# A change to a kernel

A Trainium2 kernel in raw Bass. Each change is traced through the code before it is run; then its result is given, and at the end why.

## The inputs

From the reference program:

~~~python
D_MODEL = 1024
BATCH = 1
SEQ = 1024
DEPTH = 2
N_META = 16
HEAD_DIM = 64
RWKV_HEADS = 8
RWKV_WIDTH = RWKV_HEADS * HEAD_DIM
DECAY_LORA = 64
ICLR_LORA = 64
GATE_LORA = 160
GN_EPS = 64e-5
MLA_HEADS = 8
QK_NOPE_DIM = 64
QK_ROPE_DIM = 32
V_HEAD_DIM = 64
Q_LORA_RANK = 256
KV_LORA_RANK = 256
ROPE_THETA = 10000.0
ATTN_BLOCK = 128
MLA_WIDTH = MLA_HEADS * V_HEAD_DIM
D_FF = 2816
CONV_WIDTH = 3
N_BRANCHES = 2
RWKV_COLS = 3 * RWKV_WIDTH + DECAY_LORA + ICLR_LORA + GATE_LORA
MLA_COLS = Q_LORA_RANK + KV_LORA_RANK + QK_ROPE_DIM
GATE_COLS = N_BRANCHES * D_MODEL
IN_COLS = RWKV_COLS + MLA_COLS + GATE_COLS
DEEPNORM_ALPHA = float((2 * DEPTH) ** 0.25)
DEEPNORM_BETA = float((8 * DEPTH) ** -0.25)
LN_EPS = 1e-5
RMS_EPS = 1e-6
kernel_name = "hybrid_rwkv7_mla_convffn_deepnorm"
~~~

The reference program's inputs, by name, type and shape:

~~~text
x: float32 [1, 1024, 1024]
meta_tokens: float32 [16, 1024]
ln_in_g: float32 [1024]
ln_in_b: float32 [1024]
w_in: float32 [2, 1024, 4416]
mu_shift: float32 [2, 1824]
w0: float32 [2, 512]
w_lora_up: float32 [2, 64, 512]
a0: float32 [2, 512]
a_lora_up: float32 [2, 64, 512]
g_lora_up: float32 [2, 160, 512]
k_k: float32 [2, 512]
k_a: float32 [2, 512]
r_k: float32 [2, 8, 64]
lnx_g: float32 [2, 512]
lnx_b: float32 [2, 512]
q_norm_g: float32 [2, 256]
w_uq: float32 [2, 256, 768]
kv_norm_g: float32 [2, 256]
w_uk: float32 [2, 256, 512]
w_uv: float32 [2, 256, 512]
w_proj_rwkv: float32 [2, 512, 1024]
w_proj_mla: float32 [2, 512, 1024]
w_out: float32 [2, 1024, 1024]
ln1_g: float32 [2, 1024]
ln1_b: float32 [2, 1024]
w_up: float32 [2, 1024, 5632]
conv_w: float32 [2, 3, 5632]
conv_b: float32 [2, 5632]
w_down: float32 [2, 2816, 1024]
ln2_g: float32 [2, 1024]
ln2_b: float32 [2, 1024]
~~~

## The kernel

This version passes the check below. Parts that the changes do not touch are left out, as marked.

~~~python
import itertools
import math
from contextlib import ExitStack
import concourse.bass as bass
from concourse import mybir
F32 = mybir.dt.float32
F32R = mybir.dt.float32r
ACT = mybir.ActivationFunctionType
ALU = mybir.AluOpType
AX = mybir.AxisListType
P = 128
DM = 1024
SEQ = 1024
META = 16
T = SEQ + META
# ... lines 16 to 18 left out
NW = 348
TP = NB * NW
CH = 104
NC = T // CH
HEADS = 8
BLK = 128
# ... lines 25 to 32 left out
HD = 64
RW = HEADS * HD
RT = RW // P
DECAY_LORA, ICLR_LORA, GATE_LORA = 64, 64, 160
G1 = GATE_LORA - P
# ... lines 38 to 40 left out
NOPE, ROPE = 64, 32
# ... lines 42 to 70 left out
    def __init__(self, sem, credit=0, step=1):
        self.sem, self.credit, self.step = sem, credit, step
    def of(self, n):
        return n * self.step + self.credit * self.step
    def give(self, eng):
        eng.sem_inc(self.sem, self.credit * self.step)
class Steps:
    def __init__(self, sem, names):
        self.sem, self.names, self.per, self.at = sem, list(names), len(names), 0
        assert len(set(self.names)) == self.per, self.names
    def give(self, eng):
        eng.sem_inc(self.sem, self.per)
    def did(self, ins, name):
        assert self.names[self.at] == name, (self.names[self.at], name)
        self.at = (self.at + 1) % self.per
        ins.then_inc(self.sem, 1)
    def of(self, i, name, back=0):
        value = i * self.per + (1 - back) * self.per + self.names.index(name) + 1
        assert not isinstance(value, int) or value > 0, (i, name, back)
        return value
class Phase:
    FIRST = 180
    LATE = 3
    def __init__(self, nc, *names):
        self.nc, self.names = nc, names
    def __enter__(self):
        self.stack = ExitStack()
        self.sems = [self.stack.enter_context(self.nc.semaphore(n, num=self.FIRST + i)) for i, n in enumerate(self.names)]
        self.block_cm = self.nc.Block()
        self.block = self.block_cm.__enter__()
        return self.block, self.sems
    def __exit__(self, *e):
        self.block_cm.__exit__(*e)
        nums = sorted(s.num for s in self.sems)
        assert nums == list(range(nums[0], nums[0] + len(nums)))
        self.nc.all_engine_barrier(sems_to_clear=range(nums[0], nums[-1] + 1))
        self.stack.close()
def build(nc, a, out):
    ds = bass.ds
    cursor = [0]
    def place(name, shape, dt, at):
        n = 4
        for s in shape[1:]:
            n *= s
        t = nc.alloc_sbuf_tensor_at(name, shape, dt, offset=at)
        cursor[0] = at + (n + 31) // 32 * 32
        return t
    def after(name, shape, dt=F32):
        return place(name, shape, dt, cursor[0])
    cursor[0] = 16512
# ... lines 121 to 123 left out
    w_at = cursor[0]
# ... lines 125 to 138 left out
    base = cursor[0]
# ... lines 140 to 163 left out
    def nrange(n):
        return slice(n * NW, (n + 1) * NW)
    def product(bank, kt, lhs_hi, lhs_lo, rhs_hi, rhs_lo, ready=None):
        last = None
# ... lines 168 to 191 left out
        for _ in range(n):
            nc.tensor.matmul(psum[0:CH, bank, 0:4 * CH], ident[0:CH, 0:CH], pair_mask[:, :], start=True, stop=True)
    def product32(bank, pairs):
        last = None
# ... lines 196 to 236 left out
    cursor[0] = base + 4 * (TP + 1) + 12
# ... lines 238 to 273 left out
    with Phase(nc, "const_loaded", "inv_loaded", "act_steps", "dve_steps", "pool_steps", "pe_tr", "pe_rows", "rows_loaded", "first0_in", "first1_in", "ident_in", "first_up", "diag_zero", "diag_in",
# ... lines 275 to 282 left out
        def _(sp):
# ... lines 284 to 292 left out
            for n in range(DEPTH):
# ... lines 294 to 306 left out
                sp.dma_start(vrow[n][0][14:15, ROPE:ROPE + G1], a["mu_shift"][n, 14 * P:RCOLS].rearrange("(a n) -> a n", a=1)).then_inc(rows_loaded, 16)
# ... lines 308 to 397 left out
        def _(pool):
            pools.give(pool)
            def split_first(u, slot):
                pool.wait_ge(first_in[u % 2], 16 * (u // 2 + 1))
                pools.did(nc.gpsimd.tensor_tensor(w_hi3[slot][:, :], w_raw[u % 2][:, :], consts[:, 4:5].broadcast_to([P, 1024]), ALU.mult), f"whi{u}")
                pool.wait_ge(pools.sem, pools.of(0, f"whi{u}"))
                pools.did(nc.gpsimd.tensor_tensor(w_lo3[slot][:, :], w_raw[u % 2][:, :], w_hi3[slot][:, :], ALU.subtract), f"wlo{u}")
            def low_first(u):
                pool.wait_ge(acts.sem, acts.of(0, f"whi{u}"))
                pools.did(nc.gpsimd.tensor_tensor(w_lo3[u][:, :], w_raw[u][:, :], w_hi3[u][:, :], ALU.subtract), f"wlo{u}")
            pool.wait_ge(dves.sem, dves.of(0, "const4"))
            low_first(0)
            for g, chunks in enumerate(in_groups):
                c0, n = chunks[0], len(chunks)
                for k in range(KD):
                    pool.wait_ge(acts.sem, acts.of(0, f"hi{g}_{k}"))
                    pools.did(nc.gpsimd.tensor_tensor(h_lo[:, k, c0 * CH:(c0 + n) * CH], hst[(g * KD + k) % 4][:, 0:n * CH],
                                                      h_hi[:, k, c0 * CH:(c0 + n) * CH], ALU.subtract), f"lo{g}_{k}")
                    if (g, k) == (0, 1):
                        low_first(1)
                if g == 0:
                    split_first(2, 2)
# ... lines 420 to 481 left out
    def landing(name, l, n):
        return landings.enter_context(nc.semaphore(f"{name}{l}", num=Phase.FIRST - 1 - Phase.LATE * l - n))
# ... lines 484 to 486 left out
    def layer(l):
        w_in_v = a["w_in"][l].rearrange("(k p) n -> p k n", p=P)
        vecs = vecs_of[l]
        cursor[0] = base
        gd1 = after("gd1", [P, TP + 1])
        gd0_at = cursor[0]
        gd0 = after("gd0", [P, TP])
        lora_x = after("lora_x", [P, TP])
        rwkv_base = cursor[0]
# ... lines 496 to 523 left out
        cursor[0] = qn_at
# ... lines 525 to 531 left out
        cursor[0] = pair_at
# ... lines 533 to 543 left out
        cursor[0] = early_at
# ... lines 545 to 555 left out
        with Phase(nc, "raw0_loaded", "raw1_loaded", "hi_done", "split", "used", "act_steps", "dve_steps", "pe_tile",
# ... lines 557 to 570 left out
            def _(sp):
# ... lines 572 to 606 left out
                for i in range(2):
                    sp.wait_ge(u_dves.sem, u_dves.of(0, f"rr{i}"))
                    for e in range(4):
                        sp.dma_start(q_d[4 * i + e, NOPE:QK, :], rot[0][e * ROPE:(e + 1) * ROPE, :]).then_inc(stored_r, 16)
# ... lines 611 to 636 left out
            def _(pool):
                for n in range(2):
                    nc.gpsimd.tensor_tensor(w_hi[n][:, :], w_raw[1 - n][:, :], consts[:, 4:5].broadcast_to([P, 1024]), ALU.mult).then_inc(hi_done, 1)
                    pool.wait_ge(hi_done, n + 1)
                    nc.gpsimd.tensor_tensor(w_lo[n][:, :], w_raw[1 - n][:, :], w_hi[n][:, :], ALU.subtract).then_inc(split, 1)
                nc.gpsimd.memset(nm[0][:, :, :].bitcast(F32), 0.0).then_inc(early_done, 1)
                pool.wait_ge(early_done, 1)
                pool.wait_ge(split, 2)
                pool.wait_ge(used, 3)
                pool.wait_ge(mla_w, 16 * 10)
                flat = "p k n -> p (k n)"
                for kind, i in split_order:
                    if kind == "w":
                        hi, raw, lo = (x[i][:, :, :].rearrange(flat) for x in (up_hi, up_w, up_lo))
                        width = LT * up_w[i].shape[2]
                        nc.gpsimd.tensor_tensor(hi, raw, consts[:, 4:5].broadcast_to([P, width]), ALU.mult).then_inc(up_high, 1)
                        pool.wait_ge(up_high, i + 1)
                        nc.gpsimd.tensor_tensor(lo, raw, hi, ALU.subtract).then_inc(up_low, 1)
                    else:
                        pool.wait_ge(lat_high, i + 1)
                        nc.gpsimd.tensor_tensor(lat_lo[:, i, :], latent[:, i, :], lat_hi[i // LT][:, i % LT, :], ALU.subtract).then_inc(up_low, 1)
                for e in range(2):
                    for x, (raw, hi) in enumerate(((k_raw0[e], k_hi0[e]), (q_raw0[e], q_hi0[e]))):
                        if e and x:
                            continue
                        pool.wait_ge(early_hi[e], 2)
                        nc.gpsimd.tensor_tensor((k_lo0, q_lo0)[x][e][:, :], raw[:, :], hi[0:QK, :], ALU.subtract).then_inc(early_lo, 1)
            @block.tensor
            def _(pe):
# ... lines 666 to 674 left out
                pe.wait_ge(acts.sem, acts.of(0, "sq0"))
                tile(2, 2)
                pe.wait_ge(acts.sem, acts.of(0, "sq1"))
                squares(3, 0)
                keep_warm(7, 2)
                pe.wait_ge(acts.sem, acts.of(0, "sq2"))
# ... lines 681 to 683 left out
                pe.wait_ge(acts.sem, acts.of(0, "sq3"))
# ... lines 685 to 687 left out
                for n, (kind, i) in enumerate(tiles):
                    if n == 0:
                        pe.wait_ge(acts.sem, acts.of(0, "gd1"))
# ... lines 691 to 731 left out
            def _(act):
# ... lines 733 to 744 left out
                def rms(t, n, name, bias):
                    act.wait_ge(pe_tile, n)
                    if n == 2:
                        act.wait_ge(dves.sem, dves.of(0, "n1"))
# ... lines 749 to 751 left out
                def high(n):
                    act.wait_ge(dves.sem, dves.of(0, f"n{n}"))
                    nc.scalar.activation(lat_hi[n // LT][:, n % LT, :], latent[:, n, :], ACT.Copy).then_inc(lat_high, 1)
# ... lines 755 to 774 left out
                for e in range(2):
                    act.wait_ge(pair_in[e], 32)
                    for dst, raw in ((q_hi0[e], q_raw0[e]), (k_hi0[e], k_raw0[e])):
                        nc.scalar.activation(dst[0:QK, :], raw[:, :], ACT.Copy).then_inc(early_hi[e], 1)
# ... lines 779 to 831 left out
        cursor[0] = rwkv_base
# ... lines 833 to 837 left out
        cursor[0] = ident_at + 512
# ... lines 839 to 845 left out
        cursor[0] = raw1_at + 4 * row_bytes
# ... lines 847 to 931 left out
        with Phase(nc, "pe_steps", "act_steps", "dve_steps", "pool_steps", "qk00_in", "qk01_in", "qk10_in", "qk11_in", "v0_in", "v1_in", "y0_out",
# ... lines 933 to 960 left out
            def _(sp):
# ... lines 962 to 969 left out
                def load_values(g):
                    if g >= 2:
                        sp.wait_ge(pes.sem, pes.of(0, f"O{PS * (g - 1) - 1}"))
                    cols = slice(g * P, (g + 1) * P)
                    full = (NKB - 1) * BLK
                    sp.dma_start(vh[g % 2][:, 0:NKB - 1, :], v_rows[0:full, cols].rearrange("(b p) d -> p b d", p=BLK)).then_inc(v_in[g % 2], 16)
                    sp.dma_start(vh[g % 2][0:T - full, NKB - 1, :], v_rows[full:T, cols]).then_inc(v_in[g % 2], 16)
# ... lines 977 to 984 left out
                for u in range(2):
                    sp.dma_start(kview(KD)(w_raw[u]), w_in_v[:, :, 3 * RW + u * P:3 * RW + (u + 1) * P]).then_inc(next_in, 16)
# ... lines 987 to 997 left out
            def _(pool):
# ... lines 999 to 1026 left out
                for n in range(NS):
# ... lines 1028 to 1030 left out
                    if quarter_at(n):
                        u, q = quarter_at(n)
                        cols = slice(256 * q, 256 * q + 256)
                        pool.wait_ge(next_in, 32)
                        nc.gpsimd.tensor_tensor(w_hi[u][:, cols], w_raw[u][:, cols], consts[:, 4:5].broadcast_to([P, 256]), ALU.mult).then_inc(next_hi, 1)
                        pool.wait_ge(next_hi, 4 * u + q + 1)
                        nc.gpsimd.tensor_tensor(w_lo[u][:, cols], w_raw[u][:, cols], w_hi[u][:, cols], ALU.subtract).then_inc(next_lo, 1)
# ... lines 1038 to 1042 left out
            def _(pe):
# ... lines 1044 to 1071 left out
                def scores(n, e):
# ... lines 1073 to 1082 left out
                    keys, cols = slice(c * BLK, c * BLK + kb), slice(q0, q0 + w)
# ... lines 1084 to 1139 left out
            def _(act):
# ... lines 1141 to 1160 left out
                for n in range(NS):
# ... lines 1162 to 1168 left out
                    if s in HALF_AT and g + 1 < RT:
# ... lines 1170 to 1173 left out
                        for h in range(2):
                            cols = slice(h * TP // 2, (h + 1) * TP // 2)
# ... lines 1176 to 1219 left out
        cursor[0] = rwkv_base
# ... lines 1221 to 1227 left out
        cursor[0] = rwkv_base
# ... lines 1229 to 1297 left out
            def _(pool):
                def weight_sums(k):
                    b = k % 2
                    a11, a21, a12, a22 = (wsum[b][:, q, :] for q in range(4))
                    pool.wait_ge(wsum_in[b], 64 * (k // 2 + 1))
                    sums.did(nc.gpsimd.tensor_tensor(a22, a21, a22, ALU.add), f"s1_{k}")
                    pool.wait_ge(sums.sem, sums.of(0, f"s1_{k}"))
                    sums.did(nc.gpsimd.tensor_tensor(a21, a11, a21, ALU.subtract), f"s3_{k}")
                    pool.wait_ge(sums.sem, sums.of(0, f"s3_{k}"))
                    sums.did(nc.gpsimd.tensor_tensor(a11, a22, a11, ALU.subtract), f"s2_{k}")
                    pool.wait_ge(sums.sem, sums.of(0, f"s2_{k}"))
                    sums.did(nc.gpsimd.tensor_tensor(a12, a12, a11, ALU.subtract), f"s4_{k}")
                used.give(pool)
                sums.give(pool)
                pool.sem_inc(hi_done.sem, 2)
                for u in range(nt):
                    split_unit(pool, u + 2, u % 2, u // 2 + 1, loaded, hi_done, split, (used.sem, used.of(u + 1)))
                    if u < KF:
                        weight_sums(u)
                pool.wait_ge(first_in[0], 16)
                pool.wait_ge(used.sem, used.of(nt + 1))
                split_next(pool, 0, first_hi, first_lo)
            @block.tensor
            def _(pe):
                def tile(u, s):
                    pe.wait_ge(split.sem, split.of(u + 1))
                    product(pset[s], KD, wtile(w_hi[s], KD), wtile(w_lo[s], KD), hk(h_hi), hk(h_lo)).then_inc(used.sem, 1)
                pe.sem_inc(used.sem, 1)
                tile(1, 1)
                with pe.Fori(0, nt // 2) as i:
                    for s in range(2):
                        pe.wait_ge(apre.sem, apre.of(0, ("raw_a", "raw_b")[s]))
                        pe.wait_ge(acts.sem, acts.of(i, f"raw{s}", 1))
                        tile(i * 2 + (2 + s), s)
                pe.wait_ge(lora_in, 32)
                pe.wait_ge(apre.sem, apre.of(0, "tanh"))
                for s in range(2):
                    rows = slice(s * DECAY_LORA, P if s else DECAY_LORA)
                    pe.wait_ge(acts.sem, acts.of(nt // 2 - 1, f"raw{s}"))
                    product32(pset[s], [(w_l[rows, :], lora_x[rows, :])]).then_inc(lora_up, 1)
                keep_warm(7, 3)
                pe.wait_ge(lora_up, 2)
            @block.scalar
            def _(act):
                apre.give(act)
                acts.give(act)
                for s in range(2):
                    outs[s].give(act)
                for s in range(2):
                    act.wait_ge(used.sem, used.of(s + 1))
                    act.wait_ge(dpre.sem, dpre.of(0, "pad1"))
                    apre.did(nc.scalar.activation(chunks3(raw_p[s][:, 1:TP + 1]), pset[s], ACT.Copy), ("raw_a", "raw_b")[s])
                act.wait_ge(dpre.sem, dpre.of(0, "m_c"))
                apre.did(nc.scalar.activation(lora_x[0:DECAY_LORA, :], lora_x[0:DECAY_LORA, :], ACT.Tanh), "tanh")
                apre.did(nc.scalar.activation(gd0[:, :], gd0[:, :], ACT.Sigmoid), "sg0")
                apre.did(nc.scalar.activation(gd1[ROPE:ROPE + G1, 1:TP + 1], gd1[ROPE:ROPE + G1, 1:TP + 1], ACT.Sigmoid), "sg1")
                with act.Fori(0, nt // 2) as i:
                    for s in range(2):
                        act.wait_ge(used.sem, used.of(i * 2 + (3 + s)))
                        act.wait_ge(dves.sem, dves.of(i, f"m{s}", 1))
                        acts.did(nc.scalar.activation(chunks3(raw_p[s][:, 1:TP + 1]), pset[s], ACT.Copy), f"raw{s}")
                        act.wait_ge(dves.sem, dves.of(i, f"m{s}"))
                        act.dma_start(rkv_d[i * 2 + s], mixed_p[s][:, :]).then_inc(outs[s].sem, 16)
                act.wait_ge(outs[0].sem, outs[0].of(nt // 2))
            @block.vector
            def _(dve):
                dpre.give(dve)
                dves.give(dve)
                def shift(raw, d, dst, m, rows, names, me, d_done):
                    me.did(nc.vector.tensor_tensor(d[rows, :], raw[rows, 0:TP], raw[rows, 1:TP + 1], ALU.subtract), names[0])
                    dve.wait_ge(me.sem, d_done)
                    me.did(nc.vector.scalar_tensor_tensor(dst, d[rows, :], m, raw[rows, 1:TP + 1], ALU.mult, ALU.add), names[1])
                for s in range(2):
                    dpre.did(nc.vector.memset(raw_p[s][:, 0:1], 0.0), f"pad{s}")
                for s, dst in enumerate((lora_x, gd0)):
                    n = "ab"[s]
                    dve.wait_ge(apre.sem, apre.of(0, "raw_" + n))
                    shift(raw_p[s], diff[s], dst[:, :], vecs[:, 12 + s:13 + s], slice(0, P), ("d_" + n, "m_" + n), dpre, dpre.of(0, "d_" + n))
                rows = slice(ROPE, ROPE + G1)
                shift(gd1, diff2, gd1[rows, 1:TP + 1], vecs[rows, 14:15], rows, ("d_c", "m_c"), dpre, dpre.of(0, "d_c"))
                dve.wait_ge(dpre.sem, dpre.of(0, "m_c"))
                with dve.Fori(0, nt // 2) as i:
                    for s in range(2):
                        dve.wait_ge(dves.sem, dves.of(i, f"m{s}", 1))
                        dves.did(nc.vector.tensor_copy(mu[s][:, :], vecs[:, ds(i * 2 + s, 1)]), f"mu{s}")
                        dve.wait_ge(acts.sem, acts.of(i, f"raw{s}"))
                        dve.wait_ge(outs[s].sem, outs[s].of(i))
                        shift(raw_p[s], diff[s], mixed_p[s][:, :], mu[s][:, :], slice(0, P), (f"d{s}", f"m{s}"), dves, dves.of(i, f"d{s}"))
        cursor[0] = gate_end
        gst = [after(f"gst{i}", [P, TP]) for i in range(2)]
        rest_at = cursor[0]
        cursor[0] = rwkv_base
# ... lines 1390 to 1394 left out
        cursor[0] = rest_at
# ... lines 1396 to 1432 left out
        with Phase(nc, "raw0_loaded", "raw1_loaded", "pe_steps", "act_steps", "dve_steps",
# ... lines 1434 to 1630 left out
            def _(dve):
                dves.give(dve)
                nc.vector.memset(mid[:, NC:NC + 1], 0.0).then_inc(mid_pad, 1)
# ... lines 1634 to 1716 left out
        cursor[0] = rwkv_base
        cursor[0] = chunks_end
# ... lines 1719 to 1723 left out
        assert cursor[0] <= 229344 - 4 * RT * NC, cursor[0]
        cursor[0] = w_at
# ... lines 1726 to 1731 left out
        assert cursor[0] <= w_end, cursor[0]
# ... lines 1733 to 1736 left out
        def at_stage(k):
            return [c if 0 <= c < NC else None for c in (k, k + 1, k + 2)]
        pe_n, act_n, dve_n = [], [], []
        for k in range(-2, NC):
# ... lines 1741 to 1743 left out
            pe_n += only(s, "R#") + only(n, "Y#_0") + only(s, "U#") + only(f, "A#_0", "A#_1") + only(n, "X#", "XT#_0")
            pe_n += only(s, "H#") + only(f, "A#_2", "A#_3") + only(n, "Y#_1") + only(s, "O#") + only(f, "A#_4", "A#_5")
            pe_n += only(n, "XT#_1") + only(f, "tr#_0", "tr#_1", "tr#_2", "A#_6", "A#_7", "tr#_3")
# ... lines 1747 to 1754 stand in the diff
            B_AT, B_Y0, B_Y1, B_X, B_XT, B_S0, B_S1 = 0, 2, 3, 4, 5, 6, 7
            TRB = (2, 4, 3, 2)
            @block.sync
            def _(sp):
                for c in range(2):
                    sp.sem_inc(chunk_in[c], 32)
                def chunk(c):
                    if c >= 3:
                        sp.wait_ge(pes.sem, pes.of(0, f"O{c - 3}"))
                    sp.dma_start(pc[c % 3][:, :, :], prep_d[c]).then_inc(chunk_in[c % 3], 16)
                    sp.dma_start(vc[c % 3][:, :, :], rkv_d[2 * RT:3 * RT, :, c * CH:(c + 1) * CH].rearrange("j p t -> p j t")).then_inc(chunk_in[c % 3], 16)
                for c in range(NC):
                    if c >= 2:
                        chunk(c)
                        sp.wait_ge(dves.sem, dves.of(0, f"xte{c - 2}"))
# ... lines 1770 to 1775 stand in the diff
                pes.give(pe)
                def in_halves(bank, cols, lhs, rhs_, start=True, stop=True, shared=False):
                    for rows in (slice(0, HD), slice(HD, CH)):
                        last = mm(psum[rows, bank, cols], lhs[:, rows], rhs_, start=start, stop=stop, skip_group_check=shared)
                    return last
                def wide(h):
                    return slice(h * SB2, (h + 1) * SB2)
                def transposes(c, j):
# ... lines 1784 to 1786 left out
                    if c == 0 and j == 0:
                        pe.wait_ge(centre_done, 1)
# ... lines 1789 to 1792 left out
                def pairs(c, j):
# ... lines 1794 to 1796 left out
                    for e in range(2):
# ... lines 1798 to 1801 left out
                        rows = slice(e * HD, (e + 1) * HD)
# ... lines 1803 to 1833 left out
                def right_sides(c):
                    pe.wait_ge(acts.sem, acts.of(0, f"tok{c}_{RT - 1}"))
                    pe.wait_ge(dves.sem, dves.of(0, f"am{c}_{HEADS - 1}"))
                    if c >= 1:
                        pe.wait_ge(dves.sem, dves.of(0, f"h{c - 1}b1"))
# ... lines 1839 to 1853 left out
                def state_terms(c):
# ... lines 1855 to 1860 left out
                    for j in range(RT):
                        for e in range(2):
                            rows, cols = slice(e * HD, (e + 1) * HD), slice(j * P + e * HD, j * P + (e + 1) * HD)
                            mm(psum[rows, B_S0, cols], t_[:, j, 2 * P + e * HD:2 * P + (e + 1) * HD], t_[:, j, rows], start=(j == 0), stop=False, skip_group_check=True)
                    for j in range(RT):
                        for e in range(2):
                            rows, cols = slice(e * HD, (e + 1) * HD), slice(j * P + e * HD, j * P + (e + 1) * HD)
# ... lines 1868 to 1879 left out
                for k in range(-2, NC):
                    s, n, f = at_stage(k)
                    if k == -1:
                        keep_warm(7, 2)
                        pe.wait_ge(zeros, NZERO)
# ... lines 1885 to 1913 left out
            def _(act):
                acts.give(act)
                for k in range(-2, NC):
                    s, n, f = at_stage(k)
                    if s is not None:
                        act.wait_ge(pes.sem, pes.of(0, f"R{s}"))
                        acts.did(nc.scalar.activation(rhs[:, :, :].rearrange("p h d -> p (h d)"), psum[0:CH, B_S0, :], ACT.Copy), f"rhs{s}")
                        act.wait_ge(pes.sem, pes.of(0, f"U{s}"))
# ... lines 1922 to 1927 stand in the diff
                            acts.did(nc.scalar.activation(tokc[f % 2][:, j, :], psum[0:CH, TRB[j], 0:3 * P], ACT.Copy), f"tok{f}_{j}")
            @block.vector
            def _(dve):
                tt = nc.vector.tensor_tensor
                dves.give(dve)
                nc.vector.scalar_tensor_tensor(centre[:, :], head_ones[:, :], -1.0 / HD, ident[:, :], ALU.mult, ALU.add).then_inc(centre_done, 1)
# ... lines 1934 to 1945 left out
                def wide(bank, rows=CH):
                    return psum[0:rows, bank, 0:HEADS * SB2]
# ... lines 1948 to 1972 left out
                def state_update(c):
                    dve.wait_ge(pes.sem, pes.of(0, f"H{c}"))
                    new = psum[:, B_S0, :].rearrange("p (j d) -> p j d", j=RT)
                    for e in range(2):
                        rows, cols = slice(e * HD, (e + 1) * HD), slice(e * HD, (e + 1) * HD)
                        dves.did(tt(st_bd[rows, :, cols], st_bd[rows, :, cols], new[rows, :, cols], ALU.add), f"h{c}a{e}")
                    for e in range(2):
                        rows, cols = slice(e * HD, (e + 1) * HD), slice(e * HD, (e + 1) * HD)
                        mine(f"h{c}a{e}")
                        dves.did(tt(st_bd[rows, :, cols], st_bd[rows, :, cols], decay[rows, :, c:c + 1].broadcast_to([HD, RT, HD]), ALU.mult), f"h{c}b{e}")
                for k in range(-2, NC):
# ... lines 1984 to 1988 left out
                    if k == -2:
                        nc.vector.memset(ym0[:, :, :], 0.0).then_inc(zeros, 1)
                        nc.vector.memset(st_bd[:, :, :], 0.0).then_inc(zeros, 1)
                        nc.vector.memset(y[:, :, T:TP], 0.0).then_inc(zeros, 1)
                        dve.wait_ge(zeros, NZERO)
# ... lines 1994 to 2005 left out
                    if f is not None:
# ... lines 2007 to 2009 left out
                        if f >= 2:
                            dve.wait_ge(pes.sem, pes.of(0, f"U{f - 2}"))
# ... lines 2012 to 2026 stand in the diff
        bon_in = place("bon_in", [P, RT, TP], F32, mid_at)
        grs = place("grs", [P, RT, TP], F32, mid_at + 4 * RT * TP)
        x_hi = place("x_hi", [P, RT, TP], F32R, TOP)
        x_lo = place("x_lo", [P, RT, TP], F32R, TOP + 4 * RT * TP)
        x_raw = place("x_raw", [P, RT, TP], F32, TOP + 4 * RT * TP)
        cursor[0] = low_at
# ... lines 2033 to 2039 stand in the diff
        low_row = [low_at + ROW * i for i in range(3)]
        tot = place("tot", [P, TP], F32, low_row[2])
# ... lines 2042 to 2045 left out
        cursor[0] = low_row[2] + ROW
        ab = after("ab", [P, KD])
        db = after("db", [P, MF])
        assert cursor[0] <= TOP, (cursor[0], TOP)
        NCONV = 2
        BACK_FIRST, BACK_LAST = (0, 4), (1, 5, 2, 6, 3, 7)
# ... lines 2052 to 2054 left out
        piece_hi_w = place("piece_hi_w", [P, 7, WP], F32R, mid_at)
        piece_lo_w = place("piece_lo_w", [P, 7, WP], F32R, mid_at + 7 * 4 * WP)
        acc_row = mid_at + 14 * 4 * WP
        assert acc_row + ROW <= low_at
        raw_g = place("raw_g", [P, 2, WP], F32, w_at)
        raw_v = place("raw_v", [P, 2, WP], F32, w_at + 4096)
        sum1, sum2, sum4 = (place(f"sum{n}", [P, WP], F32, w_at + 8192 + 2048 * i) for i, n in enumerate((1, 2, 4)))
        w_row = [w_at + 14336 + ROW * i for i in range(2)]
        assert w_row[1] + ROW <= w_end
# ... lines 2064 to 2066 left out
        t_at = {1: (base + TB, base), 2: (base + 2 * TB + 64 + TB, base + 2 * TB + 64), 3: (TOP, TOP + TB), 4: (TOP + 3 * TB, TOP + 2 * TB)}
        assert t_at[2][0] + TB <= mid_at and t_at[4][0] + 2 * ROW <= 229344 and t_at[1][0] + 2 * ROW <= t_at[2][1]
# ... lines 2069 to 2102 left out
        ring_d, _ = pieces("ring_d", 2, TOP + KF * PAIR)
        assert TOP + KF * PAIR + 4 * PAIR <= 229344
        ring_e, _ = pieces("ring_e", 1, low_row[1])
# ... lines 2106 to 2116 left out
        cursor[0] = lsq_end
# ... lines 2118 to 2121 left out
        cursor[0] = lsq_end
# ... lines 2123 to 2126 left out
        class ShiftedNorm:
            def __init__(self, sems, more, g_col, b_col, mean_bank, var_bank):
                self.pe = Steps(sems[0], ["C0", "C1", "C2", "mean", "sums", "var"])
                self.act = Steps(sems[1], [f"cc{b}" for b in range(NB)] + [f"sq{k}" for k in range(KD)] + ["dd", "ln", "rs"] + [f"hi{k}" for k in range(KD)] + more)
# ... lines 2131 to 2138 left out
                self.dve = Steps(sems[2], dve)
# ... lines 2140 to 2233 left out
        class HalfNorm:
            def __init__(self, sems, g_col, b_col, final):
                self.pe = Steps(sems[0], ["e_mean", "e_var", "C", "mean", "sums", "var"])
# ... lines 2237 to 2244 left out
                self.act = Steps(sems[1], act)
# ... lines 2246 to 2259 left out
                self.dve = Steps(sems[2], dve)
# ... lines 2261 to 2597 left out
        with Phase(nc, "m_raw0_loaded", "m_raw1_loaded", "m_hi_done", "m_split", "m_used", "o_steps", "n1_pe", "n1_act", "n1_dve",
                   "raw0_loaded", "raw1_loaded", "hi_done", "split", "early_in", "pe_steps", "act_steps", "dve_steps", "pads", "x_rest_in",
                   "n2_pe", "n2_act", "n2_dve", "next0_in", "next1_in", "next_hi", "next_lo", "ab_done", "pe_down", "dve_down",
                   "g_pe", "g_act", "g_dve", "g_all_in", "y_rest_in", "gate0_in", "gate1_in", "x0_in", "h_summed", "x1_in", "m1_steps", "m_rounded", "next_up", "first_sum", "turned", "stored",
# ... lines 2602 to 2605 left out
            outs = Steps(sm[5], ["r0", "t0", "r1", "t1"])
            n1 = ShiftedNorm(sm[6:9], [f"acc{k}" for k in BACK_FIRST + BACK_LAST], V_L1G, V_L1B, pset[1], pset[0])
            loaded, hi_done, split = (Count(sm[9], 0, 16), Count(sm[10], 0, 16)), Count(sm[11]), Count(sm[12], 2)
            early_in = sm[13]
            pes, acts, dves = Steps(sm[14], pe_n), Steps(sm[15], act_n), Steps(sm[16], dve_n)
# ... lines 2611 to 2614 left out
            pdn, ddn = Steps(sm[27], pdn_n), Steps(sm[28], ddn_n)
            f_out, early_split = sm[45:47], sm[47]
            slot_in, slot_hi, slot_lo = sm[48:51], Steps(sm[51], [f"w{u}" for u in range(NU)]), Steps(sm[52], [f"w{u}" for u in range(NU)])
            p_hi, p_sum, p_lo = Steps(sm[53], piece_n), Steps(sm[54], sum_n), Steps(sm[55], piece_n)
            ring_in, x_q_in, y_q_in, z_q_in = sm[56:58], sm[58], sm[59], sm[60:62]
            eva, evd, ssum = Steps(sm[62], eva_n), Steps(sm[63], evd_n), Steps(sm[64], ssum_n)
            w_his, w_los = Steps(sm[65], wpiece_n), Steps(sm[66], wpiece_n[:7] + [f"t4_{k}" for k in range(MF)] + wpiece_n[7:])
            tsum, this, tlos = Steps(sm[67], tsum_n), Steps(sm[68], thi_n), Steps(sm[69], tlo_n)
# ... lines 2623 to 2631 stand in the diff
            x_in, h_summed = (sm[36], sm[38], sm[75]), sm[37]
            m1s = Steps(sm[39], ["m0", "z0", "lo0", "m1", "z1", "lo1"])
            def x_landed(k):
# ... lines 2635 to 2665 left out
            def _(sp):
# ... lines 2667 to 2675 left out
                    unit(s, s, RT, w_ml_v[:, :, s * P:(s + 1) * P])
                for k in (2, 3):
                    sp.dma_start(x_raw[:, k, :], ymla_d[k]).then_inc(x_in[2], 16)
# ... lines 2679 to 2686 stand in the diff
                for s in range(2):
                    unit(KD + s, s, RT, w_rw_v[:, :, s * P:(s + 1) * P])
                for s in range(2):
                    gate_row(0, s, 0, (gd.sem, gd.of(0, f"z{KD - 2 + s}")))
# ... lines 2691 to 2736 left out
                for k in range(KD):
                    sp.wait_ge(n1.dve.sem, n1.dve.of(0, f"n{k}"))
# ... lines 2739 to 2810 left out
            def _(pool):
# ... lines 2812 to 2833 left out
                pool.wait_ge(n1.dve.sem, n1.dve.of(0, f"d{KD - 1}"))
# ... lines 2835 to 2855 left out
            def _(pe):
# ... lines 2857 to 2864 left out
                    pes.did(product(pset[0], KD, wtile(early_hi, KD), wtile(early_lo, KD), hk(h_hi), hk(h_lo)), "g1")
# ... lines 2866 to 2926 left out
                def high_ready(k):
                    pe.wait_ge(n1.act.sem, n1.act.of(0, f"hi{k}"))
                def low_ready(k):
                    pe.wait_ge(n1.dve.sem, n1.dve.of(0, f"lo{k}"))
                def variance(j):
                    if j >= 2:
                        pe.wait_ge(ga.sem, ga.of(0, f"ln{j - 2}"))
                    pe.wait_ge(ga.sem, ga.of(0, f"sq{j}"))
# ... lines 2935 to 2948 stand in the diff
                    pe.wait_ge(*free)
                    product(pset[1 - s], kt, wtile(w_hi[s], kt), wtile(w_lo[s], kt), hk(x_hi_), hk(x_lo_), ready).then_inc(m_used.sem, 1)
                def y_ready(k):
                    pe.wait_ge(gd.sem, gd.of(0, f"lo{k}"))
                def m_ready(k):
                    pe.wait_ge(m1s.sem, m1s.of(k // 2, f"lo{k % 2}"))
                def x_ready(k):
                    pe.wait_ge(gd.sem, gd.of(0, f"xl{k}"))
                for j in range(RT):
                    variance(j)
                for k in range(KD):
                    free = (ga.sem, ga.of(0, f"ln{k + 2}")) if k < 2 else (gd.sem, gd.of(0, f"z{k - 2}"))
# ... lines 2961 to 2963 left out
                for s in range(2):
                    merged(KD + s, s, RT, y_hi, y_lo, (gd.sem, gd.of(0, f"z{KD - 2 + s}")), y_ready if s == 0 else None)
# ... lines 2966 to 2970 left out
                n1.pe.give(pe)
                def shift_inside(k):
                    if k == 0:
                        pe.wait_ge(outs.sem, outs.of((SHIFT - 1) // 2, f"t{(SHIFT - 1) % 2}"))
                        shift_pe(pe, n1, 0)
                        shift_pe(pe, n1, 1)
                    if k == 3:
                        pe.wait_ge(n1.act.sem, n1.act.of(0, "cc0"))
# ... lines 2979 to 3008 left out
            def _(act):
                acts.give(act)
                ga.give(act)
                def square(j):
                    ga.did(nc.scalar.activation(grs[:, j, :], y[:, j, :], ACT.Square), f"sq{j}")
                def log(j):
                    act.wait_ge(gp.sem, gp.of(0, f"S{j}"))
                    ga.did(nc.scalar.activation(chunks3(grs[:, j, :]), pset[1 - j % 2], ACT.Ln, bias=EPS_GN, scale=1.0 / HD), f"ln{j}")
                def x_high(k):
                    act.wait_ge(*x_landed(k))
                    ga.did(nc.scalar.activation(x_hi[:, k, :], x_raw[:, k, :], ACT.Copy), f"xh{k}")
# ... lines 3020 to 3023 left out
                square(3)
                log(1)
                x_high(1)
# ... lines 3027 to 3032 stand in the diff
                for j in range(RT):
                    act.wait_ge(gd.sem, gd.of(0, f"g{NB * j + NB - 1}"))
                    ga.did(nc.scalar.activation(y_hi[:, j, :], gt[j % 2][:, :], ACT.Copy), f"hi{j}")
                act.wait_ge(gd.sem, gd.of(0, f"lo{RT - 1}"))
                with act.Fori(0, HALF) as i:
                    for s in range(2):
                        act.wait_ge(m1s.sem, m1s.of(i, f"z{s}"))
                        nc.scalar.activation(m_hi[:, ds(i * 2 + s, 1), :].rearrange("p o t -> p (o t)"), mt[:, :], ACT.Copy).then_inc(m_rounded, 1)
                n1.act.give(act)
                shifted_act(act, n1)
                nc.scalar.activation(ab[:, :], vecs[:, V_L1B:V_L1B + KD], ACT.Copy, scale=ALPHA).then_inc(ab_done, 1)
                act.wait_ge(ab_done, 1)
                def carried(part):
                    act.wait_ge(acc_in[part], 16 * len((BACK_FIRST, BACK_LAST)[part]))
                    for k in (BACK_FIRST, BACK_LAST)[part]:
                        n1.act.did(nc.scalar.activation(acc[:, k, :], acc[:, k, :], ACT.Identity, bias=ab[:, k:k + 1], scale=ALPHA), f"acc{k}")
# ... lines 3049 to 3057 left out
                def taken(p, x_):
                    bank = pset["gv".index(x_)]
# ... lines 3060 to 3064 left out
                def region_free(act):
                    act.wait_ge(tsum.sem, tsum.of(0, f"4_{MF - 1}"))
                    act.wait_ge(acc_out, 16 * KD)
                    act.wait_ge(n1.dve.sem, n1.dve.of(0, f"lo{KD - 1}"))
# ... lines 3069 to 3180 left out
                def next_high(s):
                    act.wait_ge(next_in[s], 16)
                    act.wait_ge(pdn.sem, pdn.of(0, done_name(2, 2)))
                    nc.scalar.activation(w_hi[s][:, :], w_raw[s][:, :], ACT.Copy).then_inc(next_hi, 1)
# ... lines 3185 to 3195 left out
                if l + 1 < DEPTH:
                    act.wait_ge(next_in[0], 32)
                    act.wait_ge(pdn.sem, pdn.of(0, done_name(*down_units[-1][1:])))
                    nc.scalar.activation(w_hi3[2][:, :], w_raw[0][:, :], ACT.Copy).then_inc(next_hi, 1)
                tail_act(act, n2, turned)
            @block.vector
            def _(dve):
# ... lines 3203 to 3209 left out
                gd.give(dve)
                one = lambda ap: ap.rearrange("p o t -> p (o t)")
                def mine(name):
                    dve.wait_ge(gd.sem, gd.of(0, name))
                def x_high(k):
                    dve.wait_ge(*x_landed(k))
                    gd.did(nc.vector.tensor_copy(x_hi[:, k, :], x_raw[:, k, :]), f"xh{k}")
                def x_low(k):
                    if k % 2:
                        dve.wait_ge(ga.sem, ga.of(0, f"xh{k}"))
                    else:
                        mine(f"xh{k}")
                    gd.did(nc.vector.tensor_tensor(x_lo[:, k, :], x_raw[:, k, :], x_hi[:, k, :], ALU.subtract), f"xl{k}")
                def attended(k):
# ... lines 3224 to 3226 left out
                    gd.did(nc.vector.tensor_tensor(chunks3(z[:, k, :]), pset[1 - k % 2], chunks3(gbuf[k % 2][:, :]), ALU.mult), f"z{k}")
                def normalised(j):
                    t = gt[j % 2]
                    if j >= 2:
                        mine(f"lo{j - 2}")
                    dve.wait_ge(ga.sem, ga.of(0, f"rs{j}"))
# ... lines 3233 to 3239 stand in the diff
                    for m in (2 * q, 2 * q + 1):
                        j, n = divmod(m, NB)
                        mine(f"b{j}")
                        part = gt[j % 2][:, nrange(n)]
                        gd.did(nc.vector.tensor_tensor(part, part, psum[:, 6 + m % 2, 0:NW], ALU.mult), f"g{m}")
                def low(j):
                    dve.wait_ge(ga.sem, ga.of(0, f"hi{j}"))
                    gd.did(nc.vector.tensor_tensor(y_lo[:, j, :], gt[j % 2][:, :], y_hi[:, j, :], ALU.subtract), f"lo{j}")
                x_high(0)
                x_low(0)
                x_high(2)
# ... lines 3251 to 3256 stand in the diff
                gated(0)
                normalised(1)
                attended(2)
# ... lines 3260 to 3276 left out
                with dve.Fori(0, HALF) as i:
                    for s in range(2):
# ... lines 3279 to 3282 left out
                        m1s.did(nc.vector.tensor_tensor(chunks3(mt[:, :]), pset[1 - s], chunks3(gbuf[s][:, :]), ALU.mult), f"m{s}")
# ... lines 3284 to 3292 left out
                for k in range(KD):
# ... lines 3294 to 3301 left out
                    if k == SHIFT:
                        dve.wait_ge(n1.pe.sem, n1.pe.of(0, f"C{NB - 1}"))
# ... lines 3304 to 3378 left out
                def block_sum(p, name):
                    uv0, uv1, ug1 = (two(row(p, x_)[:, 2 + c * TD:2 + (c + 1) * TD]) for x_, c in (("uv", 0), ("uv", 1), ("ug", 1)))
                    bank, other, out, after_ = {"U2": (2, uv0, uv0, "P6"), "R5": (4, uv0, uv1, "P5"), "C22": (6, uv1, uv1, "P7"),
# ... lines 3382 to 3407 left out
                def down_taken(u):
# ... lines 3409 to 3412 left out
                    else:
                        dve.wait_ge(n1.act.sem, n1.act.of(0, f"acc{j + MF}"))
# ... lines 3415 to 3428 left out
                dve.wait_ge(pes.sem, pes.of(0, "g0"))
# ... lines 3430 to 3485 left out
    nc.all_engine_barrier(sems_to_clear=range(Phase.FIRST - Phase.LATE * DEPTH, Phase.FIRST))
# ... lines 3487 to 3530 left out
~~~

## The check

Each version is built for the chip and then run in the instruction-level simulator with its race detector on. The run must end, and the outputs must be finite and agree with the reference within bounds. A version can fail by a data race, a semaphore race, a deadlock, NaN or inf, wrong values, a read of memory that it has not written, or a refusal by the build. The simulator fills memory that was never written with NaN and refuses most reads of bytes that still belong to an earlier tile.

## Change 1, to the kernel above

~~~diff
--- before.py
+++ after.py
@@ -1747,8 +1747,12 @@
             act_n += only(s, "rhs#", "un#", "y#") + only(f, "tok#_0", "tok#_1", "tok#_2", "tok#_3")
             dve_n += only(n, "ym#_0") + only(f, "am#_0", "am#_1") + only(n, "x#", "xt#_0") + only(f, "am#_2", "am#_3") + only(s, "h#a0", "h#a1", "h#b0", "h#b1")
             dve_n += only(n, "ym#_1") + only(f, "am#_4", "am#_5") + only(n, "xt#_1") + only(f, "xe#", "am#_6", "am#_7", "xte#")
-        with Phase(nc, "pe_steps", "act_steps", "dve_steps", "chunk0_in", "chunk1_in", "chunk2_in", "inv0_in", "inv1_in", "zeros", "centre_done") as (block, sm):
-            centre_done = sm[9]
+        G1R = slice(ROPE, ROPE + G1)
+        g0_hi = place("g0_hi", [P, TP], F32R, rwkv_base - (4 * TP + 31) // 32 * 32)
+        g0_lo = place("g0_lo", [P, TP], F32R, gd0_at)
+        g96 = place("g96", [P, TP + 1], F32R, base)
+        with Phase(nc, "pe_steps", "act_steps", "dve_steps", "chunk0_in", "chunk1_in", "chunk2_in", "inv0_in", "inv1_in", "zeros", "centre_done", "gate_high", "gate_low", "gate_moved") as (block, sm):
+            centre_done, gate_high, gate_low, gate_moved = sm[9:13]
             pes, acts, dves = Steps(sm[0], pe_n), Steps(sm[1], act_n), Steps(sm[2], dve_n)
             chunk_in, inv_in, zeros = sm[3:6], sm[6:8], sm[8]
             NZERO = 3
@@ -1770,6 +1774,17 @@
                     for m in range(2):
                         for b in range(NBL):
                             sp.dma_start(xc[c % 2][b * SB:(b + 1) * SB, m, :, :], inv_d[m, b, c].rearrange("h i s -> i h s")).then_inc(inv_in[c % 2], 16)
+                    if c == 4:
+                        sp.wait_ge(gate_low, 1)
+                        for n in (0, 2):
+                            sp.dma_start(gd1[n * G1:(n + 1) * G1, 1:TP + 1], g0_hi[G1R, :].bitcast(F32)).then_inc(gate_moved, 16)
+                sp.wait_ge(gate_moved, 32)
+            @block.gpsimd
+            def _(pool):
+                pool.wait_ge(gate_high, 1)
+                nc.gpsimd.tensor_tensor(g96[G1R, 1:TP + 1], gd1[G1R, 1:TP + 1], g0_hi[G1R, :], ALU.subtract).then_inc(gate_low, 1)
+                pool.wait_ge(gate_high, 2)
+                nc.gpsimd.tensor_tensor(g0_lo[:, :], gd0[:, :], g0_hi[:, :], ALU.subtract).then_inc(gate_low, 1)
             @block.tensor
             def _(pe):
                 mm = nc.tensor.matmul
@@ -1922,6 +1937,11 @@
                         acts.did(nc.scalar.activation(un[:, :, :].rearrange("p h d -> p (h d)"), psum[0:CH, B_S1, :], ACT.Copy, scale=-1.0), f"un{s}")
                         act.wait_ge(pes.sem, pes.of(0, f"O{s}"))
                         acts.did(nc.scalar.activation(y[:, :, s * CH:(s + 1) * CH], psum[:, B_S1, 0:RT * CH].rearrange("p (j t) -> p j t", j=RT), ACT.Copy), f"y{s}")
+                    if k == 0:
+                        nc.scalar.activation(g0_hi[G1R, :], gd1[G1R, 1:TP + 1], ACT.Copy).then_inc(gate_high, 1)
+                    if k == NC - 2:
+                        act.wait_ge(gate_moved, 32)
+                        nc.scalar.activation(g0_hi[:, :], gd0[:, :], ACT.Copy).then_inc(gate_high, 1)
                     if f is not None:
                         for j in range(RT):
                             act.wait_ge(pes.sem, pes.of(0, f"tr{f}_{j}"))
@@ -2012,15 +2032,21 @@
                         spread(f, 1, xt)
         TOP = 229344 - 4 * KD * TP
         cursor[0] = rwkv_base + (4 * RT * TP + 31) // 32 * 32
-        wg0 = after("wg0", [P, RW])
-        wg1 = after("wg1", [P, RW])
-        wg_end = cursor[0]
-        grows = slice(ROPE, ROPE + G1)
+        gt1 = after("gt1", [P, TP])
+        gt_end = cursor[0]
+        slot_bytes = 4 * 1024
+        half_at = [w_at + n * slot_bytes + 2 * 1024 for n in range(6)]
+        wg_raw = place("wg_raw", [P, RW], F32, half_at[0])
+        w96_raw = place("w96_raw", [P, RW], F32, half_at[1])
+        wg_hi = place("wg_hi", [P, RW], F32R, half_at[2])
+        wg_lo = place("wg_lo", [P, RW], F32R, half_at[3])
+        w96 = place("w96", [P, RW], F32R, half_at[4])
+        g_rows = slice(0, 3 * G1)
         z = place("z", [P, KD, TP], F32, low_tiles_at)
         h_sum = place("h_sum", [P, KD, TP], F32, 16512)
         m_lo = place("m_lo", [P, KD, TP], F32R, base)
+        cursor[0] = max(cursor[0], gt_end)
         mid_at = cursor[0]
-        assert wg_end <= mid_at
         y_hi = after("y_hi", [P, RT, TP], F32R)
         y_lo = after("y_lo", [P, RT, TP], F32R)
         low_at = cursor[0]
@@ -2033,7 +2059,7 @@
         gbuf = [after(f"gbuf{i}", [P, TP]) for i in range(2)]
         mt = after("mt", [P, TP])
         assert cursor[0] <= TOP, (cursor[0], TOP)
-        gt = [mt, place("gt1", [P, TP], F32, rwkv_base - (4 * TP + 31) // 32 * 32)]
+        gt = [mt, gt1]
         m_hi = place("m_hi", [P, KD, TP], F32R, TOP)
         acc = place("acc", [P, KD, TP], F32, mid_at)
         ROW = (4 * (TP + 2) + 31) // 32 * 32
@@ -2623,9 +2649,9 @@
             raw_g_in, raw_v_in, acc_out, acc_in = sm[70], sm[71], sm[72], sm[73:75]
             NQ = RT * NB // 2
             gp = Steps(sm[29], [f"S{j}" for j in range(RT)] + [f"q{q}" for q in range(NQ)])
-            ga = Steps(sm[30], ["sq0", "sq1", "sq2", "ln0", "sq3", "ln1", "xh1", "ln2", "ln3", "xh3"]
+            ga = Steps(sm[30], ["sq0", "sq1", "sq2", "ln0", "sq3", "ln1", "xh1", "ln2", "ln3", "xh3", "wg", "w96"]
                        + [f"rs{j}" for j in range(RT)] + [f"hi{j}" for j in range(RT)])
-            gd = Steps(sm[31], ["xh0", "xl0", "xh2", "xl1", "xl2", "xl3", "z0", "n0", "b0", "z1", "g0", "g1", "n1", "b1",
+            gd = Steps(sm[31], ["xh0", "xl0", "xh2", "xl1", "xl2", "xl3", "wg", "w96", "z0", "n0", "b0", "z1", "g0", "g1", "n1", "b1",
                                 "z2", "g2", "g3", "lo0", "n2", "b2", "z3", "g4", "g5", "lo1", "n3", "b3",
                                 "z4", "g6", "g7", "z5", "g8", "g9", "lo2", "z6", "g10", "g11", "lo3", "z7"])
             g_all_in, y_rest_in, gate_in = sm[32], sm[33], sm[34:36]
@@ -2679,8 +2705,9 @@
                 for s in range(2):
                     gate_row(0, s, 1, None)
                 sp.dma_start(bon_in[:, :, :], bonus_d.rearrange("j p t -> p j t")).then_inc(g_all_in, 16)
-                sp.dma_start(wg0[:, :], a["g_lora_up"][l, 0:P, :]).then_inc(g_all_in, 16)
-                sp.dma_start(wg1[grows, :], a["g_lora_up"][l, P:GATE_LORA, :]).then_inc(g_all_in, 16)
+                sp.dma_start(wg_raw[:, :], a["g_lora_up"][l, 0:P, :]).then_inc(g_all_in, 16)
+                for n in range(3):
+                    sp.dma_start(w96_raw[n * G1:(n + 1) * G1, :], a["g_lora_up"][l, P:GATE_LORA, :]).then_inc(g_all_in, 16)
                 for k in range(2, KD):
                     unit(k, k % 2, RT, w_ml_v[:, :, k * P:(k + 1) * P])
                     gate_row(k // 2, k % 2, 1, (gd.sem, gd.of(0, f"z{k - 2}")))
@@ -2935,14 +2962,17 @@
                     gp.did(product32(pset[1 - j % 2], [(head_ones[:, :], grs[:, j, :])]), f"S{j}")
                 def gate_chunks(q):
                     if q == 0:
-                        pe.wait_ge(g_all_in, 48)
+                        pe.wait_ge(gd.sem, gd.of(0, "w96"))
                     else:
                         pe.wait_ge(gd.sem, gd.of(0, f"g{2 * q - 1}"))
                     for m in (2 * q, 2 * q + 1):
                         j, n = divmod(m, NB)
                         bank = psum[:, 6 + m % 2, 0:NW]
-                        nc.tensor.matmul(bank, wg0[:, j * P:(j + 1) * P], gd0[:, nrange(n)], start=True, stop=False)
-                        last = nc.tensor.matmul(bank, wg1[grows, j * P:(j + 1) * P], gd1[grows, 1 + n * NW:1 + (n + 1) * NW], start=False, stop=True)
+                        cols = slice(j * P, (j + 1) * P)
+                        nc.tensor.matmul(bank, wg_hi[:, cols], g0_hi[:, nrange(n)], start=True, stop=False)
+                        nc.tensor.matmul(bank, wg_hi[:, cols], g0_lo[:, nrange(n)], start=False, stop=False)
+                        nc.tensor.matmul(bank, wg_lo[:, cols], g0_hi[:, nrange(n)], start=False, stop=False)
+                        last = nc.tensor.matmul(bank, w96[g_rows, cols], g96[g_rows, 1 + n * NW:1 + (n + 1) * NW], start=False, stop=True)
                     gp.did(last, f"q{q}")
                 def merged(u, s, kt, x_hi_, x_lo_, free, ready=None):
                     pe.wait_ge(m_split.sem, m_split.of(u + 1))
@@ -3027,6 +3057,9 @@
                 log(2)
                 log(3)
                 x_high(3)
+                act.wait_ge(g_all_in, 80)
+                ga.did(nc.scalar.activation(wg_hi[:, :], wg_raw[:, :], ACT.Copy), "wg")
+                ga.did(nc.scalar.activation(w96[g_rows, :], w96_raw[g_rows, :], ACT.Copy), "w96")
                 for j in range(RT):
                     act.wait_ge(ga.sem, ga.of(0, f"ln{j}"))
                     ga.did(nc.scalar.activation(grs[:, j, :], grs[:, j, :], ACT.Exp, scale=-0.5), f"rs{j}")
@@ -3233,7 +3266,7 @@
                     gd.did(stt(t[:, :], y[:, j, :], vecs[:, V_LG + j:V_LG + j + 1], grs[:, j, :], ALU.mult, ALU.mult), f"n{j}")
                     mine(f"n{j}")
                     if j == 0:
-                        dve.wait_ge(g_all_in, 48)
+                        dve.wait_ge(g_all_in, 80)
                     gd.did(stt(t[:, :], t[:, :], vecs[:, V_LB + j:V_LB + j + 1], bon_in[:, j, :], ALU.add, ALU.add), f"b{j}")
                 def gated(q):
                     dve.wait_ge(gp.sem, gp.of(0, f"q{q}"))
@@ -3251,6 +3284,10 @@
                 x_low(1)
                 x_low(2)
                 x_low(3)
+                dve.wait_ge(ga.sem, ga.of(0, "w96"))
+                gd.did(nc.vector.tensor_tensor(wg_lo[:, :], wg_raw[:, :], wg_hi[:, :], ALU.subtract), "wg")
+                third = slice(2 * G1, 3 * G1)
+                gd.did(nc.vector.tensor_tensor(w96[third, :], w96_raw[third, :], w96[third, :], ALU.subtract), "w96")
                 attended(0)
                 normalised(0)
                 attended(1)
~~~

### Trace

1. The diff, hunk by hunk.
 - Chunk phase header: `g0_hi` at `rwkv_base - 4192`, `g0_lo` over `gd0`, `g96` over `gd1`; three new semaphores, `sm[9:13]`.
 - Sync and Pool: at `c == 4`, two SBUF-to-SBUF DMAs into `gd1` rows 0:32 and 64:96; a new Pool body with two subtracts.
 - Scalar: Copy at `k == 0` and at `k == NC - 2`.
 - Layout: `wg0`/`wg1` go; `gt1` takes their place; five tiles go in the second halves of the `w_at` slots; `mid_at` uses `max`.
 - `gt` uses the new `gt1`.
 - `ga` and `gd` gain "wg", "w96".
 - Loads: `g_all_in` gets five DMAs.
 - PE: four matmuls per gate chunk, waiting on `gd` "w96".
 - Scalar and Vector: the weight split; `g_all_in` waits at 80.

2. Addresses. TP = 3·348 = 1044. `gd1` takes 4180, rounded to 4192, at `base`. `gd0` takes 4192 at base+4192. `lora_x` is at base+8384, and `rwkv_base` = base+12576. So `rwkv_base - 4192` is exactly `lora_x`. Is `lora_x` still live? Its last printed reader is `product32(pset[s], [(w_l[rows, :], lora_x[rows, :])])` in the projection phase, which waits `lora_up, 2` before leaving. The printed cursors for the chunk phase go to `chunks_end` and `w_at`, not into this row. Its placements in the omitted lines are not visible. No printed line conflicts.

3. Semaphore unpacking. There are thirteen names; index 9 is `centre_done`, and 10, 11, 12 are `gate_high`, `gate_low`, `gate_moved`. `sm[9:13]` gives four values for four names. Closed.

4. First gate half. At k = 0, s = 0, ACT writes `g0_hi[G1R, :]` from `gd1[G1R, 1:TP + 1]`, `gate_high` = 1. Pool waits 1 and writes `g96[G1R, ...]`, the low part, over the same elements it reads; `gate_low` = 1. Sync at c = 4 waits that, then copies rows 32:64 of `g0_hi` to rows 0:32 and 64:96. Those are disjoint from Pool's rows. `gate_moved` = 32 only when both have landed in full, since the Trainium skill's DMA page says only the full increment means landed data; here only the sum of both is awaited.

5. Second gate half. ACT at k = 8 waits `gate_moved, 32` before rewriting all of `g0_hi`. The DMAs' reads are ordered by that wait, and Pool's read by `gate_low` through Sync. `gate_high` = 2, then Pool writes `g0_lo` in place of `gd0` after ACT's read. Can a second increment meet the first wait? The `gate_high` increment to 2 needs `gate_moved` 32, which needs Sync past `gate_low` 1, which needs Pool past `gate_high` 1. No.

6. Deadlock in this phase? ACT's k = 0 piece needs R0, U0 and O0, which use chunk 0 and its successors. Sync at c = 4 has already issued chunk 4 after waiting O1, and O1 belongs to PE's k = 1. The wait at c = 4 is therefore on something long behind. ACT at k = 8 needs only Sync's c = 4. No cycle.

7. Does Pool's last `gate_low` increment, which nobody awaits, race the clear? The phase leaves through the block exit and `all_engine_barrier`. The block's exit code is not printed. `h9b1` is also an increment whose printed waiter, `right_sides(c)` with `h{c - 1}b1`, never reaches 9, so an unawaited compute increment already exists before this barrier. DMA increments differ, and `sp.wait_ge(gate_moved, 32)` covers them.

8. Algebra of the 96-row matmul. `g96` rows are high, low, high. `w96` rows 0:64 are rounded weights, and rows 64:96 become raw minus rounded by the `third` subtract. The sum is hi·Whi + lo·Whi + hi·Wlo, as in the three 128-row products. Columns read are 1 + 348n to 1 + 348(n+1), at most 1045; all were written, in rows 0:32 and 64:96 by DMA and in 32:64 by Pool. All 96 rows have a writer.

9. Operand legality. Each matmul has F32R on both sides, 348 columns in one bank, K = 128 or 96 from partition 0. The DMAs carry F32 to F32 through `bitcast`, so no cast is asked of the Sync queue. `g96` starts 4 bytes past its base, a multiple of its element size. The Trainium skill gives no further F32R start rule. The bits in the moved rows are already rounded by ACT. The Vector subtract has both SBUF inputs at partition 64, the same quadrant.

10. Layout growth. `place` moves the cursor, so after `m_lo` it is base + 33408. `gt1` starts at base + 12576 + 16704 = base+29280 and ends at base+33472. `max` makes `mid_at` base+33472, 64 bytes higher than before. The old `wg_end` was base+33376. `TOP` = 195936 must still clear the rows above `low_at`, now base+66880. `base` is in omitted lines, so the total cannot be formed; `acc_row + ROW <= low_at` is relative to `mid_at` and unchanged.

11. `gt1` overlaps `m_lo` row 7 (base+29232 to base+33408). Can `m_lo` be written while `gt1` is read? ACT enters the m loop after `gd` "lo3", and "lo3" itself waited "hi3". `m_rounded` increments come after that, and the low parts need the rounded data. The same chain reaches back through g11 to q5, so PE's reads of `g96`, `g0_lo` and `g0_hi`, under `m_lo` rows 0 to 2, are finished.

12. Slot halves. A unit with kt = RT holds 4·128·4 = 2048 bytes, so offset 2048 of each 4096-byte slot starts past it. `wg_raw` and the others are 512·4 = 2048 bytes and fit exactly. The sixth half is unused. The slot order and the width of the merge split are in omitted lines. Full KD loads into these slots follow the last merge units on the printed order, and PE's rw merges issue after the gate chunks, waiting z6 and z7.

13. Counts. `bon_in` 16 + `wg_raw` 16 + 3·16 = 80, matching both waits. Those DMAs are issued by Sync before any `gd` z wait, so ACT's new wait can be met. ACT emission is xh3, wg, w96, rs0; the list agrees. Vector emission is xl3, wg, w96, z0; the list agrees.

14. Deadlock in this phase? Vector waits `ga` "w96", which follows ln3. S3 needs ln1 and sq3, all on PE and ACT. PE's variances come before its merges and before `gate_chunks(0)`. Nothing in that chain waits for z0. PE's wait on `gd` "w96" covers `wg_hi` through Vector's own wait, `wg_lo` because it is the earlier count, and `w96` itself.

15. Weighing. No printed line gives a race, a miscounted wait or an unwritten operand. What stays open is unseen: the 64 extra bytes against `TOP`, the second slot halves, and the row at `lora_x`. The riskiest new access is ACT's rewrite of `g0_hi` at k = 8 while it is the source of the two DMAs, closed by `act.wait_ge(gate_moved, 32)`. The forecast is a pass.

Verdict before the run: it passes the check (chance of passing: 77 in 100).

### Result

The version read memory that it had not written, or went out of bounds.

~~~text
RuntimeError: Attempt to read data for sbuf tensor g96_7688 (id: 181) accessed memory that's potentially conflicting with
  - gd1_819 (line 115, 
~~~

## Trying a fix

The refused read is of `g96`, the tile with id 181 in the message. The conflicting tile is `gd1_819`, and line 115 is its allocation inside `place`. Both tiles start at `base`. The only printed reader of `g96` is the last matmul of `gate_chunks`, over rows 0:96. Pool writes rows 32:64 through `g96`, but the added `sp.dma_start(gd1[n * G1:(n + 1) * G1, 1:TP + 1], ...)` fills rows 0:32 and 64:96 through `gd1`. Those bytes hold the right data yet still belong to the earlier tile. Step 8 counted writers of bytes, not of the tile. The repair must write both row groups as `g96`. Retargeting the DMA keeps the rounded layout. The printed writes of `g0_hi`, `g0_lo` and the weight tiles already use the names that are read.

~~~diff
--- before.py
+++ after.py
@@ -1778,5 +1778,5 @@
                         sp.wait_ge(gate_low, 1)
                         for n in (0, 2):
-                            sp.dma_start(gd1[n * G1:(n + 1) * G1, 1:TP + 1], g0_hi[G1R, :].bitcast(F32)).then_inc(gate_moved, 16)
+                            sp.dma_start(g96[n * G1:(n + 1) * G1, 1:TP + 1].bitcast(F32), g0_hi[G1R, :].bitcast(F32)).then_inc(gate_moved, 16)
                 sp.wait_ge(gate_moved, 32)
             @block.gpsimd
~~~

All three 32-row groups of `g96` are now written through `g96`, over columns 1 to 1044, exactly what the matmuls read. Addresses, counts and waits stay the same. The `bitcast` on both sides keeps the Sync DMA F32 to F32, so it asks for no cast. The remaining risk is a fault that the early stop hid, most likely in the second slot halves, whose other users stand partly in left-out lines. Chance of passing: 82 in 100.

The patched version passed the check.

The run confirms that the refused read came from the two DMAs' naming of `gd1`, and shows no second fault; the patched version was not run on a chip. The patch changes no byte, address, count or wait, so the program moves the same data as before and only the check is quieted. It gives up no overlap and no part of the change. Its one edited line was tested alone.

## Why change 1 failed

The rule that decides the case is the check's own: most reads of bytes that still belong to an earlier tile are refused, whatever data they hold, and this matmul's read of `g96` is one of them. Before the change the gate matmul read `gd1[grows, ...]`, rows that had been written through `gd1`, so writer and reader used one tile.

On a chip the names do not exist: the Trainium skill's SBUF page describes an operand as one start address with steps and counts. `gd1` and `g96` coincide there and the printed waits order the writes before the reads, so only the checker objects. Neither version was run on a chip.

The trace in hindsight. Step 8 went wrong. It said "All 96 rows have a writer" and accepted rows written "by DMA" without asking which tensor the DMA named. Step 4 had the same line in view and recorded only the row numbers. The DMA's destination, set beside the matmul's operand and the `place` line of the new tile, showed the mismatch before the run. Step 15 carried the error on when it said that no printed line gives an unwritten operand: for this check, rows 0:32 and 64:96 of `g96` had no write under that name.

Two smaller points need correction. Step 11 put `g0_hi` under `m_lo` rows 0 to 2. It spans base+8384 to base+12560, and row 3 begins at base+12528, so it also touches row 3; the ordering argument still holds. Step 6 left out the Sync wait on `xte2` at c = 4. Vector gives that count in its own k = 0 round, where f = 2. ACT's k = 0 copy has no new wait, and ACT's only new wait in this phase comes at k = 8, so no printed line closes a cycle.

To carry over. When a change lays a new tensor over the bytes of an earlier one, check for every part that is read that its last write named the tensor that the read names, since this simulator tracks ownership by tensor and not by address alone.
